# A change to a kernel

A Trainium2 kernel in raw Bass. Each change is traced through the code before it is run; then its result is given, and at the end why.

## The inputs

From the reference program:

~~~python
D_MODEL = 1024
BATCH = 1
SEQ = 2048
DEPTH = 1
GRID_W = 64
CTX_LEN = 256
N_BRANCH = 4
BR_W = D_MODEL // 4
HEAD_DIM = 64
N_HEADS = BR_W // HEAD_DIM
CHUNK = 128
NA_ROWS = 8
NA_COLS = 16
LORA_W = 64
LORA_A = 64
RW_IN = 3 * BR_W + LORA_W + LORA_A
POOL_WINDOWS = (2, 4, 8, 16)
EPS = 1e-6
GN_EPS = 64e-5
IN_COLS = 10 * BR_W + RW_IN + N_BRANCH * D_MODEL
SEGMENTS = (("gm_u", BR_W), ("gm_v", BR_W), ("gm_g", BR_W),
            ("na_q", BR_W), ("na_k", BR_W), ("na_v", BR_W), ("na_g", BR_W),
            ("rw_in", RW_IN), ("rw_g", BR_W),
            ("pl_p", BR_W), ("pl_g", BR_W),
            ("merge", N_BRANCH * D_MODEL))
kernel_name = "hybrid_gmlp_natten_rwkv7_pool_dit"
_drawn_inputs = setup_inputs
def setup_inputs(seed: int = 0) -> dict:
    key = jax.random.key(seed)
    ks = jax.random.split(key, 32)
    f32 = jnp.float32
    def nrm(k, shape, s):
        return jax.random.normal(k, shape, f32) * s
    L, D, H, N = DEPTH, D_MODEL, N_HEADS, HEAD_DIM
    return {
        "x": nrm(ks[0], (BATCH, SEQ, D), 1.0),
        "c": nrm(ks[1], (BATCH, D), 1.0),
        "ctx": nrm(ks[2], (BATCH, CTX_LEN, D), 1.0),
        "c_ctx": nrm(ks[3], (D,), 1.0),
        "ada_w": nrm(ks[4], (L, D, 3 * D), 0.5 * D ** -0.5),
        "ada_b": nrm(ks[5], (L, 3 * D), 0.02),
        "norm_g": 1.0 + nrm(ks[6], (L, D), 0.05),
        "w_in": nrm(ks[7], (L, D, IN_COLS), D ** -0.5),
        "gm_ln_g": 1.0 + nrm(ks[8], (L, H, N), 0.05),
        "gm_ln_b": nrm(ks[9], (L, H, N), 0.02),
        "gm_ws": nrm(ks[10], (L, H, CHUNK, CHUNK), CHUNK ** -0.5),
        "gm_bs": 1.0 + nrm(ks[11], (L, H, CHUNK), 0.05),
        "na_rpb": nrm(ks[12], (L, H, 2 * NA_ROWS - 1, 2 * NA_COLS - 1), 0.1),
        "rw_mu": jax.random.uniform(ks[13], (L, RW_IN), f32, 0.0, 1.0),
        "rw_w0": jax.random.uniform(ks[14], (L, 2, BR_W), f32, -6.0, -1.0),
        "rw_w2": nrm(ks[15], (L, 2, LORA_W, BR_W), 0.1),
        "rw_a0": nrm(ks[16], (L, 2, BR_W), 0.1),
        "rw_a2": nrm(ks[17], (L, 2, LORA_A, BR_W), 0.1),
        "rw_kk": 0.85 + nrm(ks[18], (L, BR_W), 0.05),
        "rw_ka": 1.0 + nrm(ks[19], (L, BR_W), 0.05),
        "rw_rk": nrm(ks[20], (L, H, N), 0.1),
        "rw_gn_g": 1.0 + nrm(ks[21], (L, BR_W), 0.05),
        "rw_gn_b": nrm(ks[22], (L, BR_W), 0.02),
        "pl_w": nrm(ks[23], (L, H, N, N), N ** -0.5),
        "pl_scale": 1.0 + nrm(ks[24], (L, BR_W), 0.1),
        "w_br": nrm(ks[25], (L, N_BRANCH, BR_W, D), BR_W ** -0.5),
        "w_out": nrm(ks[26], (L, D, D), D ** -0.5),
        "final_g": 1.0 + nrm(ks[27], (D,), 0.05),
    }
def setup_inputs(seed=0):
    import zlib
    import numpy as np
    out = dict(_drawn_inputs(seed))
    spreads = {}
    factors = {'ctx': 3.475,
     'c_ctx': 2.74,
     'ada_b': 3.502,
     'norm_g': 3.258,
     'gm_ln_g': 22.473,
     'gm_ln_b': 50.59,
     'gm_bs': 21.47,
     'na_rpb': 200.0,
     'rw_w2': 6.31,
     'rw_a0': 8.0,
     'rw_kk': 199.707,
     'rw_ka': 4.63,
     'rw_gn_g': 51.897,
     'rw_gn_b': 200.0,
     'pl_scale': 16.559}
    for name, (base, spread) in spreads.items():
        noise = np.random.default_rng([zlib.crc32(name.encode()), seed]).standard_normal(out[name].shape)
        drawn = base * np.exp(spread * noise) if base else spread * noise
        out[name] = __import__('jax').numpy.asarray(drawn.astype(out[name].dtype))
    for name, factor in factors.items():
        out[name] = (out[name] * factor).astype(out[name].dtype)
    return out
~~~

## The kernel

This version passes the check below. Parts that the changes do not touch are left out, as marked.

~~~python
import numpy as np
import concourse.bass as bass
from concourse import mybir
from contextlib import ExitStack
F32 = mybir.dt.float32
F32R = mybir.dt.float32r
ALU = mybir.AluOpType
ACT = mybir.ActivationFunctionType
AX = mybir.AxisListType
P = 128
D = 1024
KT = D // P
CTX = 256
SEQ = 2048
NT = CTX + SEQ
BLK = 512
NB = SEQ // BLK
# ... lines 18 to 23 left out
GRID = 64
NDR = 15
# ... lines 26 to 28 left out
    return nc.Fori(first, end, engines=bass.OrderedEngineSet([eng.engine]), hint_back_edge=True)
class Signal:
    def __init__(self, ctx, nc, name):
        self.sem = ctx.enter_context(nc.semaphore(name))
# ... lines 33 to 41 left out
def front_stage(nc, t, s):
# ... lines 43 to 51 left out
    with ExitStack() as ctx:
        sb = lambda name, shape, dt=F32: ctx.enter_context(nc.sbuf_tensor(name, shape, dt))
        sem = lambda name: ctx.enter_context(nc.semaphore(name))
# ... lines 55 to 58 left out
        wh, wl = sb("w_hi", [P, 7, 4, P], F32R), sb("w_lo", [P, 7, 4, P], F32R)
# ... lines 60 to 72 left out
        ps = ctx.enter_context(nc.psum_tensor("proj_ps", [P, 8, BLK], F32))
# ... lines 74 to 86 left out
        w_sum, w_hi, w_lo, p_done = sem("w_sums"), sem("w_hi_ready"), sem("w_lo_ready"), sem("products_done")
        ev, gated, c_ev = sem("evicted"), sem("gates_done"), sem("ctx_evicted")
        stored = [sem(n) for n in ("z_11_stored", "z_21_stored", "z_22_stored", "z_12_stored")]
# ... lines 90 to 92 left out
        V, A, T, G = nc.vector, nc.scalar, nc.tensor, nc.gpsimd
# ... lines 94 to 102 left out
        def _(sp):
# ... lines 104 to 106 left out
            def reload(q, turn, at):
                sp.wait_ge(w_lo, turn * 7 + (7 + {A11: 4, A21: 5, A22: 6, A12: 7}[q]))
                load_raw(q, at)
            def store(q, col, half, n, gates):
# ... lines 111 to 113 left out
                sp.dma_start(to.rearrange("a p t -> p (a t)"), zs[:, q, :]).then_inc(stored[q], 16)
# ... lines 115 to 156 left out
            def single(half, after):
# ... lines 158 to 163 left out
                sp.sem_inc(stored[Z21], 16)
                sp.sem_inc(stored[Z22], 16)
            for i, name in enumerate(("c", "c_ctx")):
                src = t["c"].rearrange("a (k p) -> p (a k)", p=P) if i == 0 else t["c_ctx"].rearrange("(k p) -> p k", p=P)
                sp.dma_start(cc[:, i, :], src).then_inc(c_in, 16)
# ... lines 169 to 173 left out
            for j in range(4):
                sp.dma_start(ada[:, 2 * j:2 * j + 2, :], w[:, 2 * j:2 * j + 2, 0:2 * D]).then_inc(ada_in[j], 16)
# ... lines 176 to 209 left out
            for q in range(4):
                sp.wait_ge(stored[q], 16 * 2 * NTURN)
# ... lines 212 to 221 left out
        def _(act):
            def mean_square(n, x, at):
                A.activation(junk, x, ACT.Square, accum_out=ss[:, at:at + 1]).then_inc(sq_done, 1)
                act.wait_ge(sq_done, n + 1)
                A.activation(rt[:, at:at + 1], ss[:, at:at + 1], ACT.Sqrt, bias=s["eps"][:], scale=1.0 / D).then_inc(rms_done, 1)
# ... lines 227 to 246 left out
            def split_w(turn, i):
                q = W_SOURCE[i]
                if not is_turn(turn, 0):
                    act.wait_ge(p_done, turn * 7 + (i - 6))
                if i in (0, 2, 5):
                    act.wait_ge(raw_in[q], turn * 16 + 16)
                else:
                    act.wait_ge(w_sum, turn * 4 + {1: 2, 3: 4, 4: 4, 6: 4}[i])
                A.copy(wh[:, i, :, :], raw[:, q, :, :]).then_inc(w_hi, 1)
# ... lines 256 to 273 left out
            A.activation(s["mod"][:, 1, 2 * KT:3 * KT], cc[:, 0, :], ACT.Silu).then_inc(silu_c, 1)
            act.wait_ge(sc_zero, 1)
            A.activation(sc[:, :, 0:2].rearrange("p k s -> p s k"), cc[:], ACT.Silu).then_inc(silu_c, 1)
# ... lines 277 to 370 left out
        def _(dve):
# ... lines 372 to 401 left out
            def split_w(turn, i):
                dve.wait_ge(w_hi, turn * 7 + (i + 1))
                V.tensor_tensor(wl[:, i, :, :], raw[:, W_SOURCE[i], :, :], wh[:, i, :, :].bitcast(F32), ALU.subtract).then_inc(w_lo, 1)
            def evict(turn, n):
# ... lines 406 to 408 left out
                if q is not None and not is_turn(turn, 0):
                    dve.wait_ge(stored[q], turn * 16)
# ... lines 411 to 439 left out
            def single(half):
# ... lines 441 to 449 left out
                for q in (Z11, Z12):
                    dve.wait_ge(stored[q], turn * 16)
# ... lines 452 to 616 left out
        def _(pe):
# ... lines 618 to 628 left out
            def product(turn, i, fresh=None, c=None):
                pe.wait_ge(w_lo, turn * 7 + (i + 1))
# ... lines 631 to 656 left out
            def single(half):
                turn = half * NTURN + SINGLE
                pe.wait_ge(w_lo, turn * 7 + 7)
# ... lines 660 to 704 left out
class Results:
    def __init__(self, ctx, nc, name, results):
        self.sem = ctx.enter_context(nc.semaphore(name))
# ... lines 708 to 715 left out
    def after(self, eng, turn, result):
        eng.wait_ge(self.sem, turn * self.each + self.at[result])
# ... lines 718 to 723 left out
NC_ALL = NT // CH
# ... lines 725 to 727 left out
def recurrence_local_stage(nc, t, s, chain):
    with ExitStack() as ctx:
        sb = lambda name, shape, dt=F32: ctx.enter_context(nc.sbuf_tensor(name, shape, dt))
        sem = lambda name: ctx.enter_context(nc.semaphore(name))
# ... lines 732 to 743 left out
        MB, MK = sb("m_b", [P, 2, 2, 2, 2, 2, CH]), sb("m_k", [P, 2, 2, 2, 2, CH])
# ... lines 745 to 753 left out
        par = sb("rw_params", [P, 7, 2])
# ... lines 755 to 759 left out
        ps = ctx.enter_context(nc.psum_tensor("rw_ps", [P, 8, BLK], F32))
# ... lines 761 to 797 left out
        def _(sp):
# ... lines 799 to 807 left out
            sp.dma_start(par[:, 0, :], row(t["rw_kk"])).then_inc(consts_in, 16)
            sp.dma_start(par[:, 1, :], row(t["rw_ka"])).then_inc(consts_in, 16)
            sp.dma_start(par[:, 2, :], t["rw_rk"].rearrange("l (m h) n -> (h n) (l m)", h=2)).then_inc(consts_in, 16)
            for d in range(2):
                sp.dma_start(par[:, 3 + d, :], row(t["rw_w0"][:, d, :])).then_inc(consts_in, 16)
                sp.dma_start(par[:, 5 + d, :], row(t["rw_a0"][:, d, :])).then_inc(consts_in, 16)
# ... lines 814 to 831 left out
            src = pad[:].rearrange("r (a c) -> r a c", a=1).to_broadcast([4 * NDR, GRID, 2 * GRID - 1])
            sp.dma_start(t["rpbPad"][:, :, 0:2 * GRID - 1], src).then_inc(pad_out, 16)
# ... lines 834 to 843 left out
        def _(pool):
# ... lines 845 to 878 left out
            def unit(n, d, nxt):
                mb = MB[:, d].rearrange("p q g m a t -> p (q g m) a t")[:, :, 0, :]
# ... lines 881 to 886 left out
        V, A, T = nc.vector, nc.scalar, nc.tensor
# ... lines 888 to 892 left out
        def _(dve):
# ... lines 894 to 914 left out
            def decay(n, d):
# ... lines 916 to 919 left out
                if d:
                    end = chunks(L[:])[:, :, CH - 1:CH].to_broadcast([P, 8, CH])
# ... lines 922 to 951 left out
                done(V.scalar_tensor_tensor(chunks(AR[:, d, 0, :, :]), chunks(kk[:]), -1.0, padded(d, d), ALU.mult, ALU.mult), "A")
# ... lines 953 to 1045 left out
        def _(act):
            act.wait_ge(consts_set.sem, 8)
            def scaled(n):
# ... lines 1049 to 1348 left out
def recurrence_stage(nc, t, s):
    with ExitStack() as ctx:
        chain = {"P": ctx.enter_context(nc.sbuf_tensor("chunk_p", [P, 2, NC_ALL, 2, CH], F32)),
                 "Q": ctx.enter_context(nc.sbuf_tensor("chunk_q", [P, 2, NC_ALL, 2, CH], F32)),
                 "tot": ctx.enter_context(nc.sbuf_tensor("chunk_decay", [P, 2, NC_ALL, 2], F32)),
                 "centre": ctx.enter_context(nc.sbuf_tensor("head_centre", [P, P], F32))}
        recurrence_local_stage(nc, t, s, chain)
        recurrence_chain_stage(nc, t, s, chain)
def recurrence_chain_stage(nc, t, s, chain):
    with ExitStack() as ctx:
        sb = lambda name, shape, dt=F32: ctx.enter_context(nc.sbuf_tensor(name, shape, dt))
        sem = lambda name: ctx.enter_context(nc.semaphore(name))
        CL, CC, NCK = SEQ // CH, CTX // CH, BLK // P
        AHEAD, EACH, STEPS, NK = 2, 8, NC_ALL - 2, 2 * NCK * 2
        assert STEPS == AHEAD + EACH * NB
        S = sb("states", [P, CL + 1, 2, 2, CH])
# ... lines 1365 to 1374 left out
        ps = ctx.enter_context(nc.psum_tensor("chain_ps", [P, 8, BLK], F32))
        p_done, s_done = sem("state_products"), sem("states_done")
        ada_in, ada_b_in, gate_ps, gate_row, gsc_set = (sem(n) for n in ("ada_gate_in", "ada_gate_bias_in", "gate_products", "gate_row_set", "silu_c_set"))
        w_in, bias_in, gn_in = sem("gm_w_in"), sem("gm_bias_in"), sem("gn_in")
        wt_ps, wt_set, wsum_ps, bias_set = (sem(n) for n in ("gm_w_turned", "gm_w_set", "gm_w_sums", "gm_bias_set"))
        v_in, ug_in, g_in, y_in, b_in, out_stored = ([sem(f"{n}{i}") for i in range(2)] for n in ("gm_v_in", "gm_ug_in", "g_in", "rw_y_in", "rw_bonus_in", "out_stored"))
# ... lines 1381 to 1399 left out
        V, A, T, G = nc.vector, nc.scalar, nc.tensor, nc.gpsimd
# ... lines 1401 to 1414 left out
        def _(sp):
# ... lines 1416 to 1438 left out
            def load_gates(b):
# ... lines 1440 to 1442 left out
                sp.dma_start(gin[:, b % 2, 4:6, :], t["bonusT"][:, :, lat].rearrange("m p t -> p m t")).then_inc(b_in[b % 2], 16)
                sp.dma_start(rg[:, b % 2, :, :], z(T_RG, cols(b))).then_inc(b_in[b % 2], 16)
            def load_ada(n):
                if n:
                    sp.wait_ge(gate_ps, n)
                src = t["ada_w"].rearrange("l (k p) n -> p (l k) n", p=P)[:, 2 * n:2 * n + 2, 2 * D:3 * D]
                sp.dma_start(ada[:], src).then_inc(ada_in, 16)
            def store(m, b, n):
                sp.dma_start(t["branchT"][m:m + 2, :, b * BLK:(b + 1) * BLK].rearrange("m p t -> p m t"), gout[:, n % 2]).then_inc(out_stored[n % 2], 16)
            load_v(0)
            sp.dma_start(wraw, t["gm_ws"].rearrange("l g p q -> p (l g) q")).then_inc(w_in, 16)
# ... lines 1454 to 1462 left out
            sp.dma_start(ada_bias[:], t["ada_b"].rearrange("l (m p) -> p (l m)", p=P)[:, 2 * KT:3 * KT]).then_inc(ada_b_in, 16)
# ... lines 1464 to 1494 left out
            for i in range(2):
                sp.wait_ge(out_stored[i], 16 * NB)
# ... lines 1497 to 1517 left out
        def _(pe):
# ... lines 1519 to 1545 left out
            def gate(n, i):
# ... lines 1547 to 1555 left out
            pe.wait_ge(w_in, 16)
# ... lines 1557 to 1630 left out
        def _(act):
# ... lines 1632 to 1649 left out
            def gates(b):
                act.wait_ge(b_in[b % 2], 32 * (b // 2 + 1))
# ... lines 1652 to 1684 left out
        def _(dve):
# ... lines 1686 to 1704 left out
            def scaled(b, p):
# ... lines 1706 to 1722 left out
            V.tensor_copy(gsc[:, :, 0], s["mod"][:, 1, 2 * KT:3 * KT]).then_inc(gsc_set, 1)
# ... lines 1724 to 1781 left out
            dve.wait_ge(gate_ps, NB)
# ... lines 1783 to 1794 left out
            dve.wait_ge(gate_ps, NB + 1)
            by_block = ps[:, 5, 2 * P:4 * P].rearrange("p (m j q) -> p j m q", m=2, q=32)
            V.tensor_tensor(s["mod"][:, 0, 2 * KT:3 * KT].rearrange("p (j m) -> p j m", m=2), by_block[:, :, :, 0],
                            ada_bias[:].rearrange("p (j m) -> p j m", m=2), ALU.add)
def attention_stage(nc, t, s):
    ROWS, KR, BAND = SEQ // GRID, 8, 8 * GRID
    PADW = 2 * GRID - 1
    KEYS = BAND + CTX
    with ExitStack() as ctx:
        sb = lambda name, shape, dt=F32: ctx.enter_context(nc.sbuf_tensor(name, shape, dt))
        sem = lambda name: ctx.enter_context(nc.semaphore(name))
# ... lines 1806 to 1816 left out
        EDGE = 8
        pp, s2, s4, s8 = (s["wo_rows"][:, n * (SEQ + 2 * EDGE):(n + 1) * (SEQ + 2 * EDGE)] for n in range(4))
        dd, pg = sb("pool_diff", [P, 2, SEQ]), v[:, :, 0:SEQ]
        edge = sb("pool_edge", [P, 2, 2, EDGE])
# ... lines 1821 to 1827 stand in the diff
        silu_done, v_turned, v_copied, q_scaled = sem("na_silu"), sem("v_turned"), sem("v_copied"), sem("q_scaled")
        row = lambda name, r: Results(ctx, nc, name, r)
        fs, fp = row("front_scalar", ["e0", "e1"]), row("front_products", ["S"])
        fv = row("front_vector", ["b0", "n0", "b1", "n1"])
# ... lines 1832 to 1838 stand in the diff
        half = lambda h: slice(h * CH, (h + 1) * CH)
        side = lambda p, h: h if p == 0 else 1 - h
        EDGES = [r for r in range(ROWS) if r < 4 or r > ROWS - 4]
        def place(r):
            start = min(max(r - 4, 0), ROWS - KR)
# ... lines 1844 to 1846 left out
        valid = lambda r: 0 <= r < ROWS
        STEPS = range(ROWS + 3)
        PARTS = ((0, 16), (16, 28), (28, ROWS))
        @block.sync
        def _(sp):
            lat = slice(Z_LAT, Z_LAT + SEQ)
            z = lambda a, c: t["zT"][a:a + 2, :, c].rearrange("m p t -> p m t")
            sp.dma_start(v[:, :, 0:CTX], z(T_V, slice(Z_CTX, Z_CTX + CTX))).then_inc(loads["v"], 16)
            sp.dma_start(v[:, :, CTX:NT], z(T_V, lat)).then_inc(loads["v"], 16)
            for p in range(2):
                for h in range(2):
                    src = bass.AP(tensor=t["rpbPad"].tensor, offset=(2 * p + h) * NDR * GRID * 2 * GRID + GRID - 1,
                                  ap=[[PADW, GRID], [GRID * 2 * GRID, NDR], [1, GRID]])
                    sp.dma_start(bias[half(side(p, h)), p, :].rearrange("q (r c) -> q r c", c=GRID), src).then_inc(bias_in, 16)
            sp.dma_start(k[:, :, 0:CTX], z(T_K, slice(Z_CTX, Z_CTX + CTX))).then_inc(loads["k"], 16)
# ... lines 1862 to 1866 left out
            sp.dma_start(pp[:, EDGE:EDGE + SEQ], t["zT"][T_PP, :, lat]).then_inc(pool_in, 16)
            sp.dma_start(t["gateRow"].rearrange("(k p) -> p k", p=P), s["mod"][:, 0, 2 * KT:3 * KT]).then_inc(gate_out, 16)
            sp.wait_ge(v_turned, 17)
            sp.dma_start(pg, z(T_PG, lat)).then_inc(pg_in, 16)
            sp.wait_ge(plw_set, 1)
            for g in range(4):
                sp.dma_start(plw[half(g % 2), g // 2, half(g % 2)], t["pl_w"][0, g, :, :]).then_inc(plw_in, 16)
            sp.dma_start(pls[:], t["pl_scale"].rearrange("l (m p) -> p (l m)", p=P)).then_inc(plw_in, 16)
            sp.wait_ge(diff_set, 1)
            sp.dma_start(pp[:, EDGE:EDGE + SEQ], t["zT"][T_PP + 1, :, lat]).then_inc(pool_in, 16)
            for first, end in PARTS:
                if first == PARTS[1][0]:
                    sp.wait_ge(gate_out, 16)
                    fp.after(sp, D // GRID - 1, "S")
                    sp.dma_start(q[:, 0, 0:D], t["gateRow"].rearrange("(a d) -> a d", a=1).to_broadcast([P, D])).then_inc(gate_in, 16)
# ... lines 1882 to 1887 stand in the diff
                    for h in range(2):
                        sp.dma_start(t["branchT"][2 + p, half(h), c], ng[half(p), side(p, h), c]).then_inc(stored, 16)
            for b in range(NB):
# ... lines 1891 to 1898 stand in the diff
            pool.wait_ge(bias_in, 16 * 4)
            for h in range(2):
                w = bias[half(h), :, :].rearrange("p m (r c) -> p (m r) c", c=GRID)
# ... lines 1902 to 1911 left out
            for r in (2, 3):
                fv.after(pool, r - 2, "b1")
                set_window(r)
            pool.wait_ge(v_turned, 17)
            nc.gpsimd.memset(plw, 0.0).then_inc(plw_set, 1)
            estep.step(pool, nc.gpsimd.memset(edge[:], 1.0))
            for g, w in enumerate((2, 4, 8, 16)):
# ... lines 1919 to 1921 left out
                for i in range(EDGE - (r - 1), EDGE):
                    estep.step(pool, nc.gpsimd.memset(edge[half(g % 2), g // 2, 1, i:i + 1], w / (r + EDGE - i)))
# ... lines 1924 to 1929 left out
            for p in range(2):
# ... lines 1931 to 1943 left out
                pool.sem_inc(diff_set, 1)
# ... lines 1945 to 1948 left out
        def _(act):
# ... lines 1950 to 1955 left out
            for cols in (slice(0, BLK), slice(BLK, SEQ)):
                A.activation(q[:, :, cols], q[:, :, cols], ACT.Copy, scale=CH ** -0.5).then_inc(q_scaled, 1)
            def exps(r, p):
                fv.after(act, r, f"n{p}")
# ... lines 1960 to 1969 left out
            for n in STEPS:
# ... lines 1971 to 1974 left out
                if valid(n):
                    exps(n, 1)
                if n == 1:
# ... lines 1978 to 1984 stand in the diff
                x = st[:, r % 4, p, :]
                fp.after(dve, r, "S")
                if r >= 1:
                    fs.after(dve, r - 1, f"e{p}")
                fv.own(dve, r, V.tensor_tensor_reduce(out=sall[:, p, :], in0=ps[:, 2 * p:2 * p + 2, :].rearrange("p b k -> p (b k)")[:, 0:KEYS],
                                                      in1=wins[:, window(r), p, :], scale=1.0, scalar=-3e38, op0=ALU.add, op1=ALU.max,
                                                      accum_out=x[:, 0:1]), f"b{p}")
                fv.done(V.tensor_scalar(x[:, 1:2], x[:, 0:1], -1.0, None, ALU.mult), f"n{p}")
            dve.wait_ge(wins_zero, 1)
            for n in STEPS:
                if valid(n - 3):
# ... lines 1996 to 2000 left out
                    bvg.done(V.tensor_tensor(cols, ps[:, 7, BR:BR + P].rearrange("c (h q) -> c h q", h=2), cols, ALU.mult), "g")
                if valid(n):
                    order = [0, 1, 4, 2, 3] + list(range(ROWS - 3, ROWS))
# ... lines 2004 to 2017 left out
                if SCALED <= n < SCALED + KT:
                    if n == SCALED:
                        dve.wait_ge(gate_in, 16)
                        dve.wait_ge(s["wo_in"], 16 * KT)
# ... lines 2022 to 2029 stand in the diff
                    last = V.scalar_tensor_tensor(gate, ps[:, 2 * (b % 2) + p, :], pls[:, p:p + 1], gate, ALU.mult, ALU.mult)
                last.then_inc(pl_out, 1)
        @block.tensor
        def _(pe):
# ... lines 2034 to 2044 left out
            def scores(r):
                start = place(r)[0]
                pe.wait_ge(q_scaled, 1 if (r + 1) * GRID <= BLK else 2)
                if r >= 1:
                    fv.after(pe, r - 1, "b1")
# ... lines 2050 to 2054 left out
                fp.done(last, "S")
# ... lines 2056 to 2065 left out
            def values(r):
# ... lines 2067 to 2069 left out
                if r >= 1:
                    bvg.after(pe, r - 1, "g")
                for p in range(2):
                    for j in range(6):
                        rows = ve[:, j - 4, :] if j >= 4 else vo[:, start // 2 + j, :] if odd else ve[:, 2 + start // 2 + j, :]
                        for h in range(2):
                            hd = side(p, h)
# ... lines 2077 to 2082 stand in the diff
                if valid(n - 2):
# ... lines 2084 to 2101 stand in the diff
        sb = lambda name, shape, dt=F32: ctx.enter_context(nc.sbuf_tensor(name, shape, dt))
        sem = lambda name: ctx.enter_context(nc.semaphore(name))
        def split(name, shape):
            with ExitStack() as under:
# ... lines 2106 to 2124 stand in the diff
        x_in, fg_in = [sem("xr_in0"), sem("xr_in1")], sem("final_g_in")
        stored = [sem("out_stored0"), sem("out_stored1")]
        vec = Results(ctx, nc, "out_vector", ["res", "rec", "norm"])
        sca = Results(ctx, nc, "out_scalar", ["ss", "rt"])
        end_v, end_a = Signal(ctx, nc, "last_rows_vector"), Signal(ctx, nc, "last_rows_scalar")
        block = ctx.enter_context(nc.Block())
# ... lines 2131 to 2177 stand in the diff
                        load_x(4 * n)
                        load_x(4 * n + 1)
                load_x(4 * n + 2)
                load_x(4 * n + 3)
# ... lines 2182 to 2188 stand in the diff
                A.copy(b_hi[:, i % 2, :, :], br[:, i % 2, :, :]).then_inc(b_h, 1)
            def rows(g):
                vec.after(act, g, "res")
                sca.own(act, g, A.activation(ps[:, g % 4, :, :].rearrange("p b d -> p (b d)"), xr[:, g % 2, :], ACT.Square,
                                             accum_out=ss[:, g % 2:g % 2 + 1]), "ss")
                sca.own(act, g, A.activation(rt[:, g % 2:g % 2 + 1], ss[:, g % 2:g % 2 + 1], ACT.Sqrt, bias=s["eps"][:], scale=1.0 / D), "rt")
            def store(g):
                vec.after(act, g, "norm")
                act.dma_start(o_rows[g], xr[:, g % 2, :]).then_inc(stored[g % 2], 16)
            split_w(0, 0)
# ... lines 2199 to 2216 stand in the diff
                    split_b(n, 2)
                    split_b(n, 3)
                for p in range(NP):
# ... lines 2220 to 2222 left out
                    A.copy(pair(y_hi, p), pair(y, p)).then_inc(y_h, 1)
                if n + 1 < NB:
                    split_b(n + 1, 0)
                    split_b(n + 1, 1)
# ... lines 2227 to 2233 left out
            for b in range(2):
# ... lines 2235 to 2237 left out
                end_a.mark(A.activation(rt[:, b:b + 1], sums[b], ACT.Sqrt if b else ACT.Identity, bias=rt[:, 0:1] if b else s["eps"][:], scale=1.0 / D))
                act.wait_ge(end_a.sem, 2 * b + 2)
            act.wait_ge(end_v.sem, 4)
            act.dma_start(o_rows[NTT - 1], xr[:, 1, :]).then_inc(stored[1], 16)
            for par in range(2):
                act.wait_ge(stored[par], 16 * NTT // 2)
        @block.vector
        def _(dve):
            def split_w(i, h):
                dve.wait_ge(w_h, 2 * i + h + 1)
                V.tensor_tensor(w_part(w_lo, i, h), w_part(w, i, h), plain(w_part(w_hi, i, h)), ALU.subtract).then_inc(w_l, 1)
            def split_b(n, i):
                dve.wait_ge(b_h, 4 * n + i + 1)
                V.tensor_tensor(b_lo[:, i % 2, :, :], br[:, i % 2, :, :], plain(b_hi[:, i % 2, :, :]), ALU.subtract).then_inc(b_l, 1)
# ... lines 2252 to 2254 left out
            def split_y(n, p):
                dve.wait_ge(y_h, 4 * n + p + 1)
                V.tensor_tensor(pair(y_lo, p), pair(y, p), plain(pair(y_hi, p)), ALU.subtract).then_inc(y_l, 1)
            def multiply(n, i, p):
                dve.wait_ge(gate_in[p][i % 2], 32 * n + 16 * (i // 2) + 16)
                dve.wait_ge(units, 16 * n + 4 * i + p + 1)
                to = gate[:, p, :, :] if i else pair(y, p)
                V.tensor_tensor(to, gate[:, p, :, :], ps[:, p, :, :], ALU.mult).then_inc(gated, 1)
            def add(n, i, p):
# ... lines 2264 to 2266 left out
                V.tensor_tensor(pair(y, p), pair(y, p), gate[:, p, :, :], ALU.add).then_inc(added, 1)
# ... lines 2268 to 2273 left out
                sca.after(dve, g, "rt")
                vec.own(dve, g, V.reciprocal(rs[:, g % 2:g % 2 + 1], rt[:, g % 2:g % 2 + 1]), "rec")
                vec.own(dve, g, V.scalar_tensor_tensor(xr[:, g % 2, :], xr[:, g % 2, :], rs[:, g % 2:g % 2 + 1], fg[:], ALU.mult, ALU.mult), "norm")
# ... lines 2277 to 2282 stand in the diff
                        multiply(n, i, p)
                        if i:
# ... lines 2285 to 2293 stand in the diff
                split_y(n, 3)
                if n == 0:
                    for k in range(KT):
                        split_wo(k)
                if n + 1 < NB:
                    split_b(n + 1, 0)
                    split_b(n + 1, 1)
# ... lines 2301 to 2309 left out
            for b in range(2):
                cols = slice(b * BLK, (b + 1) * BLK)
# ... lines 2312 to 2316 left out
            dve.wait_ge(end_a.sem, 4)
            end_v.step(dve, V.reciprocal(rs[:, 1:2], rt[:, 1:2]))
            end_v.step(dve, V.scalar_tensor_tensor(xr[:, 1, :], xr[:, 1, :], rs[:, 1:2], fg[:], ALU.mult, ALU.mult))
# ... lines 2320 to 2327 stand in the diff
                    pe.wait_ge(gated, 16 * n + 4 * i - 3 + p)
                elif n:
                    sca.after(pe, 4 * n - 4 + p, "ss")
                for c in range(2):
                    cols = slice((2 * p + c) * P, (2 * p + c + 1) * P)
                    for k in range(2):
                        o, hi, lo = ps[:, p, c, :], w_hi[:, i, k, cols], w_lo[:, i, k, cols]
                        T.matmul(o, hi, b_hi[:, i % 2, k, :], start=(k == 0), stop=False)
                        T.matmul(o, hi, b_lo[:, i % 2, k, :], start=False, stop=False)
                        last = T.matmul(o, lo, b_hi[:, i % 2, k, :], start=False, stop=(k == 1))
                last.then_inc(units, 1)
            def tile_upper(q):
                rows = slice(q * P, (q + 1) * P)
                pe.wait_ge(gated, 13 + q)
                for k in range(KT):
# ... lines 2343 to 2345 left out
                    for b in range(2):
                        T.matmul(ps[:, q, b, :], y_hi[:, k, rows], wo_hi[:, k, b * BLK:(b + 1) * BLK], start=(k == 0), stop=False)
                        T.matmul(ps[:, q, b, :], y_lo[:, k, rows], wo_hi[:, k, b * BLK:(b + 1) * BLK], start=False, stop=False)
            def tile_lower(q):
                for k in range(KT):
# ... lines 2351 to 2354 left out
            def tile(n, q):
                rows = slice(q * P, (q + 1) * P)
                pe.wait_ge(gated, 16 * n + 13 + q)
                if (n, q) == (NB - 1, 3):
                    for b in range(2):
                        for k in range(KT):
                            o, cols = ps[:, q, b, :], slice(b * BLK, (b + 1) * BLK)
                            T.matmul(o, y_hi[:, k, rows], wo_hi[:, k, cols], start=(k == 0), stop=False)
                            T.matmul(o, y_hi[:, k, rows], wo_lo[:, k, cols], start=False, stop=False)
                            last = T.matmul(o, y_lo[:, k, rows], wo_hi[:, k, cols], start=False, stop=(k == KT - 1))
                        if b == 0:
                            last.then_inc(first_bank, 1)
                else:
                    for k in range(KT):
                        if q == 0 and k % 2 == 0:
                            pe.wait_ge(y_l, 4 * n + k // 2 + 1)
                        for b in range(2):
                            o, cols = ps[:, q, b, :], slice(b * BLK, (b + 1) * BLK)
                            T.matmul(o, y_hi[:, k, rows], wo_hi[:, k, cols], start=(k == 0), stop=False)
                            T.matmul(o, y_hi[:, k, rows], wo_lo[:, k, cols], start=False, stop=False)
                            last = T.matmul(o, y_lo[:, k, rows], wo_hi[:, k, cols], start=False, stop=(k == KT - 1))
                last.then_inc(tiles, 1)
            for n in range(NB):
                for i in range(4):
                    for p in range(NP):
# ... lines 2380 to 2384 left out
                    tile_lower(1)
                for q in range(2 if n == 0 else 0, 4):
                    tile(n, q)
# ... lines 2388 to 2401 stand in the diff
        "w_br", "w_out", "final_g"]
def hybrid_layer_kernel(nc, t, stages=None):
    with ExitStack() as ctx:
        ctx.enter_context(nc.allow_non_contiguous_dma(reason="parameters as columns"))
        s = {name: ctx.enter_context(nc.sbuf_tensor(name, shape, F32)) for name, shape in (
            ("ident", [P, P]), ("ones", [P, P]), ("heads", [P, P]), ("head_mean", [P, P]), ("eps", [P, 1]), ("gn_eps", [P, 1]),
            ("mod", [P, 2, 24]), ("gscale", [P, 2, KT]))}
        for stage in (stages or STAGES):
            stage(nc, t, s)
SCRATCH = {"zT": (T_END, P, ZPAD), "gT": (2, 2, P, NT), "yT": (2, 2, P, NT),
           "bonusT": (2, P, NT), "branchT": (8, P, SEQ), "rpbPad": (60, GRID, 2 * GRID), "gateRow": (D,), "gatesT": (32, P, SEQ)}
def kernel(**inputs):
# ... lines 2414 to 2425 left out
    t["out"] = nc.dram_tensor("out", (1, SEQ, D), F32, kind="ExternalOutput").ap()
# ... lines 2427 to 2429 left out
~~~

## The check

Each version is built for the chip and then run in the instruction-level simulator with its race detector on. The run must end, and the outputs must be finite and agree with the reference within bounds. A version can fail by a data race, a semaphore race, a deadlock, NaN or inf, wrong values, a read of memory that it has not written, or a refusal by the build. The simulator fills memory that was never written with NaN and refuses most reads of bytes that still belong to an earlier tile.

## Change 1, to the kernel above

~~~diff
--- before.py
+++ after.py
@@ -1821,7 +1821,7 @@
         plw, pls = v[:, :, SEQ:SEQ + P], sb("pool_scale", [P, 2])
         ps = ctx.enter_context(nc.psum_tensor("na_ps", [P, 8, BLK], F32))
         pool_in, pg_in, plw_in, plw_set, diff_set = (sem(n) for n in ("pool_in", "pool_gate_in", "pool_w_in", "pool_w_set", "pool_diff_set"))
-        pl_ps, pl_out, pl_silu, pl_stored = sem("pool_products"), sem("pool_out_ready"), sem("pool_silu"), sem("pool_stored")
+        pl_ps, pl_out, pl_silu, pl_stored = sem("pool_products"), sem("pool_out_ready"), sem("pool_silu"), s["pl_stored"]
         estep, pstep = Signal(ctx, nc, "pool_edge_step"), Signal(ctx, nc, "pool_step")
         loads = {n: sem("na_in_" + n) for n in ("q", "k", "v", "g")}
         bias_in, bias_set, wins_zero, win_set = sem("bias_in"), Signal(ctx, nc, "bias_set"), sem("windows_zero"), sem("window_set")
@@ -1832,7 +1832,7 @@
         bvc, bvr, bvg = row("turned_context", ["PC"]), row("outputs_scaled", ["r", "o"]), row("outputs_gated", ["g"])
         bs = row("back_scalar", ["P0", "P1"])
         bt, bo, bot = row("probs_turned", ["T0", "T1", "TC"]), row("values_done", ["O"]), row("outputs_turned", ["OT"])
-        stored, gate_out, gate_in, scaled = sem("na_stored"), sem("gate_row_out"), sem("gate_rows_in"), sem("wo_scaled")
+        stored, gate_out, gate_in, scaled = s["na_stored"], sem("gate_row_out"), sem("gate_rows_in"), sem("wo_scaled")
         SCALED = 23
         block = ctx.enter_context(nc.Block())
         V, A, T = nc.vector, nc.scalar, nc.tensor
@@ -1882,6 +1882,16 @@
                     sp.wait_ge(diff_set, 2)
                     for m in range(KT):
                         sp.dma_start(s["wo_rows"][:, m * D:(m + 1) * D], t["w_out"][0, m * P:(m + 1) * P, :]).then_inc(s["wo_in"], 16)
+                if end == ROWS:
+                    fp.after(sp, ROWS - 1, "S")
+                    sp.wait_ge(scaled, KT)
+                    load_merge_w(sp, t, s, 0, 0)
+                    load_merge_rows(sp, t, s, 0, 0)
+                    load_merge_gate(sp, t, s, 0, 0, 0)
+                    load_merge_gate(sp, t, s, 0, 0, 1)
+                    load_merge_w(sp, t, s, 0, 1)
+                    load_merge_gate(sp, t, s, 0, 0, 2)
+                    load_merge_gate(sp, t, s, 0, 0, 3)
                 bvg.after(sp, end - 1, "g")
                 c = slice(first * GRID, end * GRID)
                 for p in range(2):
@@ -1891,8 +1901,6 @@
                 sp.wait_ge(pl_out, b + 1)
                 c = slice(b * BLK, (b + 1) * BLK)
                 sp.dma_start(t["branchT"][6:8, :, c].rearrange("m p t -> p m t"), pg[:, :, c]).then_inc(pl_stored, 16)
-            sp.wait_ge(stored, 64 * len(PARTS))
-            sp.wait_ge(pl_stored, 16 * NB)
         @block.gpsimd
         def _(pool):
             nc.gpsimd.memset(wins[:, :, :, BAND:KEYS], 0.0).then_inc(wins_zero, 1)
@@ -1978,7 +1986,9 @@
                     act.wait_ge(loads["g"], 64)
                     A.activation(ng[:], ng[:], ACT.Silu).then_inc(silu_done, 1)
             act.wait_ge(pg_in, 16)
-            A.activation(pg, pg, ACT.Silu).then_inc(pl_silu, 1)
+            for b in range(NB):
+                c = slice(b * BLK, (b + 1) * BLK)
+                A.activation(pg[:, :, c], pg[:, :, c], ACT.Silu).then_inc(pl_silu, 1)
         @block.vector
         def _(dve):
             def front(r, p):
@@ -2022,8 +2032,8 @@
                     rows = s["wo_rows"][:, (n - SCALED) * D:(n - SCALED + 1) * D]
                     V.tensor_tensor(rows, rows, q[:, 0, 0:D], ALU.mult).then_inc(scaled, 1)
             dve.wait_ge(plw_in, 16 * 5)
-            dve.wait_ge(pl_silu, 1)
             for b in range(NB):
+                dve.wait_ge(pl_silu, b + 1)
                 dve.wait_ge(pl_ps, b + 1)
                 for p in range(2):
                     gate = pg[:, p, b * BLK:(b + 1) * BLK]
@@ -2077,6 +2087,16 @@
                             last = T.matmul(ps[half(h), 7, p * CH:(p + 1) * CH], prt[:, r % 2, p, j * P + h * CH:j * P + (h + 1) * CH],
                                             rows[:, p * P + hd * CH:p * P + (hd + 1) * CH], start=(j == 0), stop=(j == 5))
                 bo.done(last, "O")
+            def pool_products(b):
+                if b == 0:
+                    pe.wait_ge(diff_set, 2)
+                    pe.wait_ge(plw_in, 16 * 5)
+                    fv.after(pe, ROWS - 1, "b1")
+                if b >= 2:
+                    pe.wait_ge(pl_out, b - 1)
+                for p in range(2):
+                    last = T.matmul(ps[:, 2 * (b % 2) + p, :], plw[:, p, :], dd[:, p, b * BLK:(b + 1) * BLK], start=True, stop=True)
+                last.then_inc(pl_ps, 1)
             for n in STEPS:
                 if valid(n):
                     scores(n)
@@ -2084,18 +2104,13 @@
                     values(n - 2)
                 if valid(n - 1):
                     turn_probs(n - 1)
+                if n >= ROWS and n < ROWS + 2:
+                    pool_products(n - ROWS)
                 if valid(n - 2):
                     bvr.after(pe, n - 2, "o")
                     bot.done(T.transpose(ps[:, 7, BR:BR + P], on[:], s["ident"][:]), "OT")
-            pe.wait_ge(diff_set, 2)
-            pe.wait_ge(plw_in, 16 * 5)
-            bvg.after(pe, ROWS - 1, "g")
-            for b in range(NB):
-                if b >= 2:
-                    pe.wait_ge(pl_out, b - 1)
-                for p in range(2):
-                    last = T.matmul(ps[:, 2 * (b % 2) + p, :], plw[:, p, :], dd[:, p, b * BLK:(b + 1) * BLK], start=True, stop=True)
-                last.then_inc(pl_ps, 1)
+            pool_products(2)
+            pool_products(3)
 def merge_and_output_stage(nc, t, s):
     NP, NTT = 4, SEQ // P
     with ExitStack() as ctx:
@@ -2106,19 +2121,20 @@
                 rows = under.enter_context(nc.sbuf_tensor(f"{name}_rows", shape, F32))
             lo = sb(f"{name}_lo", shape, F32R)
             return rows, sb(f"{name}_hi", shape, F32R), lo
+        gate, br, w = s["merge_gate"], s["merge_rows"], s["merge_w"]
+        sb("m_gate_place", [P, 4, 2, BLK])
+        b_lo, w_lo = sb("mb_lo", [P, 2, 2, BLK], F32R), sb("mw_lo", [P, 4, 2, D], F32R)
+        y, y_hi, y_lo = split("y", [P, KT, BLK])
+        b_hi, w_hi = sb("mb_hi", [P, 2, 2, BLK], F32R), sb("mw_hi", [P, 4, 2, D], F32R)
         wo, wo_lo = s["wo_rows"][:, 0:KT * D].rearrange("p (k n) -> p k n", k=KT), s["wo_lo"]
         wo_hi = sb("wo_hi", [P, KT, D], F32R)
-        w, w_hi, w_lo = split("mw", [P, 4, 2, D])
-        y, y_hi, y_lo = split("y", [P, KT, BLK])
-        br, b_hi, b_lo = split("mb", [P, 2, 2, BLK])
-        gate = sb("m_gate", [P, 4, 2, BLK])
         xr, fg = sb("x_res", [P, 2, D]), sb("final_g_rows", [P, D])
         ss, rt, rs = sb("out_ss", [P, 2]), sb("out_rt", [P, 2]), sb("out_rs", [P, 2])
         ps = ctx.enter_context(nc.psum_tensor("late_ps", [P, 4, 2, BLK], F32))
-        w_in, w_h, w_l = [sem(f"w_in{i}") for i in range(5)], sem("w_hi_ready"), sem("w_lo_ready")
-        b_in, b_h, b_l = [sem("b_in0"), sem("b_in1")], sem("b_hi_ready"), sem("b_lo_ready")
+        w_in, w_h, w_l = s["w_in"], sem("w_hi_ready"), sem("w_lo_ready")
+        b_in, b_h, b_l = s["rows_in"], sem("b_hi_ready"), sem("b_lo_ready")
         wo_h, wo_l = sem("wo_hi_ready"), sem("wo_lo_ready")
-        gate_in = [[sem(f"gate_in{p}{par}") for par in range(2)] for p in range(NP)]
+        gate_in = s["gate_in"]
         units, gated, added = sem("merge_products"), sem("gated"), sem("y_added")
         y_h, y_l = sem("y_hi_ready"), sem("y_lo_ready")
         tiles, first_bank = sem("out_products"), sem("first_bank_products")
@@ -2131,47 +2147,34 @@
         V, A, T = nc.vector, nc.scalar, nc.tensor
         x_rows = t["x"].rearrange("a (n p) d -> (a n) p d", p=P)
         o_rows = t["out"].rearrange("a (n p) d -> (a n) p d", p=P)
-        w_brs = t["w_br"].rearrange("l i (k p) n -> p (l i) k n", p=P)
         plain = lambda a: a.bitcast(F32)
         pair = lambda a, p: a[:, 2 * p:2 * p + 2, :]
-        w_part = lambda a, i, h: a[:, 0, :, h * BLK:(h + 1) * BLK] if i == 0 else a[:, i, h, :]
+        w_part = lambda a, i, h: a[:, i, :, h * BLK:(h + 1) * BLK]
         @block.sync
         def _(sp):
-            def load_gate(n, i, p):
-                src = t["gatesT"][8 * i + 2 * p:8 * i + 2 * p + 2, :, n * BLK:(n + 1) * BLK]
-                sp.dma_start(gate[:, p, :, :], src.rearrange("m p t -> p m t")).then_inc(gate_in[p][i % 2], 16)
-            def load_b(n, i):
-                src = t["branchT"][2 * i:2 * i + 2, :, n * BLK:(n + 1) * BLK]
-                sp.dma_start(br[:, i % 2, :, :], src.rearrange("m p t -> p m t")).then_inc(b_in[i % 2], 16)
             def load_x(g):
                 if g >= 2:
                     sp.wait_ge(stored[g % 2], g // 2 * 16)
                 sp.dma_start(xr[:, g % 2, :], x_rows[g]).then_inc(x_in[g % 2], 16)
-            def load_w(i):
-                sp.dma_start(w[:, i, :, :], w_brs[:, i, :, :]).then_inc(w_in[i], 16)
-            sp.dma_start(w_part(w, 0, 0), w_brs[:, 0, :, 0:BLK]).then_inc(w_in[0], 16)
-            load_b(0, 0)
-            load_gate(0, 0, 0)
-            load_gate(0, 0, 1)
-            sp.dma_start(w_part(w, 0, 1), w_brs[:, 0, :, BLK:D]).then_inc(w_in[4], 16)
-            load_gate(0, 0, 2)
-            load_gate(0, 0, 3)
-            load_w(1)
-            load_b(0, 1)
+            sp.wait_ge(s["na_stored"], 64 * 3)
+            sp.wait_ge(s["pl_stored"], 16 * NB)
+            load_merge_w(sp, t, s, 1, 0)
+            load_merge_rows(sp, t, s, 0, 1)
+            load_merge_w(sp, t, s, 1, 1)
             for n in range(NB):
                 for i in range(4):
                     for p in range(NP):
                         if p == 3 and (n, i) < (NB - 1, 2):
                             sp.wait_ge(units, 16 * n + 4 * i + 4)
-                            load_b(*((n, i + 2) if i < 2 else (n + 1, i - 2)))
+                            load_merge_rows(sp, t, s, *((n, i + 2) if i < 2 else (n + 1, i - 2)))
                         if (n, i) < (NB - 1, 3):
                             if i:
                                 sp.wait_ge(added, 12 * n + 4 * i - 3 + p)
                             else:
                                 sp.wait_ge(gated, 16 * n + p + 1)
-                            load_gate(*((n, i + 1) if i < 3 else (n + 1, 0)), p)
-                        if n == 0 and i < 2 and p == 1:
-                            load_w(i + 2)
+                            load_merge_gate(sp, t, s, *((n, i + 1) if i < 3 else (n + 1, 0)), p)
+                        if n == 0 and i < 2 and p in (1, 2):
+                            load_merge_w(sp, t, s, i + 2, p - 1)
                     if n == 0 and i == 1:
                         sp.dma_start(fg[:], t["final_g"].rearrange("(a d) -> a d", a=1).to_broadcast([P, D])).then_inc(fg_in, 16)
                     if i == 2:
@@ -2182,7 +2185,7 @@
         @block.scalar
         def _(act):
             def split_w(i, h):
-                act.wait_ge(w_in[4 if (i, h) == (0, 1) else i], 16)
+                act.wait_ge(w_in[i][h], 16)
                 A.copy(w_part(w_hi, i, h), w_part(w, i, h)).then_inc(w_h, 1)
             def split_b(n, i):
                 act.wait_ge(b_in[i % 2], 32 * n + 16 * (i // 2) + 16)
@@ -2199,18 +2202,18 @@
             split_b(0, 0)
             split_w(0, 1)
             split_w(1, 0)
+            split_b(0, 1)
             split_w(1, 1)
-            split_b(0, 1)
             for k in range(0, 4):
                 A.copy(wo_hi[:, k, :], wo[:, k, :]).then_inc(wo_h, 1)
             split_w(2, 0)
+            split_b(0, 2)
             split_w(2, 1)
-            split_b(0, 2)
             for k in range(4, KT):
                 A.copy(wo_hi[:, k, :], wo[:, k, :]).then_inc(wo_h, 1)
             split_w(3, 0)
+            split_b(0, 3)
             split_w(3, 1)
-            split_b(0, 3)
             for n in range(NB):
                 if n:
                     store(4 * n - 1)
@@ -2277,6 +2280,7 @@
             split_w(0, 0)
             split_b(0, 0)
             split_w(0, 1)
+            dve.wait_ge(s["na_stored"], 64 * 3)
             for n in range(NB):
                 for i in range(4):
                     for p in range(NP):
@@ -2285,9 +2289,9 @@
                             add(n, i, p)
                         if n and (i, p) == (0, 1):
                             normalise(4 * n - 1)
-                        if n == 0 and i < 3 and p < 2:
-                            split_w(i + 1, p)
-                        if p == 2 and (i < 3 if n == 0 else i in (1, 2)):
+                        if n == 0 and i < 3 and p != (1 if i else 0) and p < 3 + (i == 0):
+                            split_w(i + 1, 0 if p < 2 else 1)
+                        if p == (1 if i else 2) and (i < 3 if n == 0 else i in (1, 2)):
                             split_b(n, i + 1)
                         if i == 3 and p:
                             split_y(n, p - 1)
@@ -2320,8 +2324,8 @@
         @block.tensor
         def _(pe):
             def unit(n, i, p):
-                if n == 0 and (i == 0 and p % 2 == 0 or p == 0):
-                    pe.wait_ge(w_l, 2 * i + 2 if i else p // 2 + 1)
+                if n == 0 and p % 2 == 0:
+                    pe.wait_ge(w_l, 2 * i + p // 2 + 1)
                 if p == 0:
                     pe.wait_ge(b_l, 4 * n + i + 1)
                 if i:
@@ -2388,14 +2392,31 @@
 def late_stages(nc, t, s):
     EDGE = 8
     with ExitStack() as ctx:
+        sem = lambda name: ctx.enter_context(nc.semaphore(name))
         with ExitStack() as under:
             s["wo_rows"] = under.enter_context(nc.sbuf_tensor("wo_rows", [P, 4 * (SEQ + 2 * EDGE)], F32))
         s["wo_lo"] = ctx.enter_context(nc.sbuf_tensor("wo_lo", [P, KT, D], F32R))
-        with ExitStack() as edges:
-            edges.enter_context(nc.sbuf_tensor("wo_rows_end", [P, 8 * EDGE], F32))
-            s["wo_in"] = ctx.enter_context(nc.semaphore("wo_in"))
-            attention_stage(nc, t, s)
+        ctx.enter_context(nc.sbuf_tensor("wo_rows_end", [P, 8 * EDGE], F32))
+        with ExitStack() as under:
+            s["merge_gate"] = under.enter_context(nc.sbuf_tensor("m_gate", [P, 4, 2, BLK], F32))
+            s["merge_rows"] = under.enter_context(nc.sbuf_tensor("mb_rows", [P, 2, 2, BLK], F32))
+            s["merge_w"] = under.enter_context(nc.sbuf_tensor("mw_rows", [P, 4, 2, D], F32))
+        s["wo_in"] = sem("wo_in")
+        s["gate_in"] = [[sem(f"gate_in{p}{par}") for par in range(2)] for p in range(4)]
+        s["rows_in"] = [sem("b_in0"), sem("b_in1")]
+        s["w_in"] = [[sem(f"w_in{i}{h}") for h in range(2)] for i in range(4)]
+        s["na_stored"], s["pl_stored"] = sem("na_stored"), sem("pool_stored")
+        attention_stage(nc, t, s)
         merge_and_output_stage(nc, t, s)
+def load_merge_gate(sp, t, s, n, i, p):
+    src = t["gatesT"][8 * i + 2 * p:8 * i + 2 * p + 2, :, n * BLK:(n + 1) * BLK]
+    sp.dma_start(s["merge_gate"][:, p, :, :], src.rearrange("m p t -> p m t")).then_inc(s["gate_in"][p][i % 2], 16)
+def load_merge_rows(sp, t, s, n, i):
+    src = t["branchT"][2 * i:2 * i + 2, :, n * BLK:(n + 1) * BLK]
+    sp.dma_start(s["merge_rows"][:, i % 2, :, :], src.rearrange("m p t -> p m t")).then_inc(s["rows_in"][i % 2], 16)
+def load_merge_w(sp, t, s, i, h):
+    src = t["w_br"].rearrange("l i (k p) n -> p (l i) k n", p=P)[:, i, :, h * BLK:(h + 1) * BLK]
+    sp.dma_start(s["merge_w"][:, i, :, h * BLK:(h + 1) * BLK], src).then_inc(s["w_in"][i][h], 16)
 STAGES = (front_stage, recurrence_stage, late_stages)
 _INS = ["x", "c", "ctx", "c_ctx", "ada_w", "ada_b", "norm_g", "w_in", "gm_ln_g", "gm_ln_b", "gm_ws", "gm_bs", "na_rpb",
         "rw_mu", "rw_w0", "rw_w2", "rw_a0", "rw_a2", "rw_kk", "rw_ka", "rw_rk", "rw_gn_g", "rw_gn_b", "pl_w", "pl_scale",
~~~

### Trace

1. Diff in order.
   - Attention: `pl_stored` and `na_stored` come from `s`.
   - Attention SP, last part: seven preloads into merge gate, rows and w; the final store waits go.
   - ACT: the pool gate SiLU is cut into four, and DVE waits `pl_silu` per block.
   - PE: `pool_products` 0 and 1 move into the loop at n=32 and 33, on banks 0-3. The `bvg` wait is replaced by `fv` "b1".
   - Merge: new allocation order, shared semaphores, w loaded by halves, split order changed on ACT and DVE, PE `w_l` waits changed.
   - `late_stages`: early address reservations and three load helpers.

2. Placement. `merge_gate` takes 16 KiB, `merge_rows` 8 and `merge_w` 32, at offsets 0, 16 and 24 KiB. They are released, so attention tensors use the same bytes. In merge, `m_gate_place` (16 KiB), `b_lo` (8) and `w_lo` (32) land on exactly those offsets. So `w_lo` is in place over `w`, and `b_lo` over `br`. `split("y", ...)` follows at 56 KiB.

3. Space. The merge tensors are 16+8+32+16+16+8+32+32+8+4 = 172 KiB = 176128 B. `wo_lo` plus `wo_rows_end` adds 33024, the shared constants 2312 and the small columns 24. The sum is 211488 B against about 212,800 (about 208 KiB). The growth over the old version is the 256 B of `wo_rows_end`, and about 1,300 B remain. It fits.

4. Do the preloads hit live attention data? They cover offsets 0 to 32 KiB. The printed waits are `fp.after(sp, ROWS - 1, "S")`, after which scores no longer read q and k, and `scaled >= 8`, after which `q[:, 0, 0:D]` is dead. Lines 1806-1816, which place the tensors, are left out, so the overlap cannot be confirmed. The waits match q and k lying there.

5. Do removed waits leave stores open? Per part there are 4 stores of 16, so 3 parts give 192 = `64 * 3`; pool gives 64 = `16 * NB`. Merge SP waits for both before `load_merge_w(..., 1, 0)` and before rows (0,1), which read attention's `branchT[2:4]`. DVE waits `na_stored` before writing y. ACT writes only `b_hi[0]` and `w_hi[0]` before it waits on `w_in[1][0]`. Whether those bytes held `ng` or `pg` depends on the left-out placement.

6. Pool products. b=0 writes banks 0 and 1, b=1 banks 2 and 3. Row 31's scores in banks 0-3 are read by DVE up to "b1", which b=0 awaits. In the steady loop `scores(n)` holds banks 0-3 while `turn_probs(n - 1)` is issued, so the transposes must use other banks; values use bank 7. b=2 waits `pl_out >= 1` and b=3 waits `>= 2`, both after the PE loop. DVE reaches b=0 without needing those. No cycle appears. SiLU pieces 1 to 4 match `pl_silu, b + 1`.

7. Merge loads. w_in[i][h] gets 16 each, and the sequence is (0,0),(0,1),(1,0),(1,1), then `p in (1, 2)` with h = p-1 for i+2 = 2, 3. That is each half once. ACT splits w as (0,0),(0,1),(1,0),(1,1),(2,0),(2,1),(3,0),(3,1), so `w_h >= 2 * i + h + 1` is right. Reload of a rows slot waits `units, 16n+4i+4`, after which PE has finished with `b_lo` and `b_hi`.

8. DVE splits of w, run by hand. The prologue does (0,0) and (0,1), so `w_l` = 2. The loop has `if n == 0 and i < 3 and p != (1 if i else 0) and p < 3 + (i == 0): split_w(i + 1, 0 if p < 2 else 1)`.
   - i=0: excluded p is 0 and the limit is p < 4, so p = 1, 2 and 3 all pass. The calls are `split_w(1, 0)`, `split_w(1, 1)` and `split_w(1, 1)` again.
   - i=1: excluded p is 1 and the limit is p < 3, so p=0 gives (2,0) and p=2 gives (2,1).
   - i=2: likewise (3,0) and (3,1).
   Half (1,1) is thus split twice.

9. Does something make the second split harmless? It waits `w_h >= 4`, already met. It computes `w_part(w, 1, 1)` minus `w_hi` into `w_lo`. By step 2, w and `w_lo` are the same bytes, so it now reads the first low part and writes lo - hi, about -hi. It is not idempotent.

10. Is the second write ordered with PE? `unit(0, 1, 2)` waits `w_l >= 2 * 1 + 1 + 1 = 4`, reached by the first (1,1) split at p=2, and `gated >= 1 + 2 = 3`, reached by `multiply(0, 0, 2)`. Its matmuls read `w_lo[:, 1, k, 512:768]`. The second split follows `multiply(0, 0, 3)`, which waits only `units >= 4`, i.e. unit (0,0,3). Nothing makes DVE wait for unit (0,1,2), and nothing makes that unit wait for `w_l` = 5. So the read and the write of the same SBUF bytes are unordered.

11. The excess continues. `w_l` is 5 before `split_w(2, 0)`, yet `unit(0, 2, 0)` waits `w_l >= 5`, meant to signal that very split. DVE issues it only at i=1, p=0, after `multiply(0, 1, 0)`. The unit then has `b_l >= 3` and `gated >= 5` as other gates. DVE's `split_b(0, 2)` comes at i=1, p=1, after `split_w(2, 0)` on DVE's strict FIFO. That narrows this case. For `unit(0, 2, 2)`, `w_l >= 6` is met by (2,0), while (2,1) is issued at i=1, p=2 after `multiply(0, 1, 2)`, whose increment of `gated` to 7 is the unit's other gate. So `w_lo[2, h1]` can be read while being written.

12. Deadlock is excluded here, since the surplus increment only loosens PE's waits. If the run went on, the branch 1 columns read after the second split would nearly cancel, since hi*b plus about -hi*b leaves little: finite wrong values.

13. Weighing. The duplicate `split_w(1, 1)` is certain on every schedule. Its overwrite is unordered with PE's reads in unit (0,1,2), and the unordered access to `w_lo` is met before any output comparison. A data race is forecast first, with wrong values as the consequence behind it.

Verdict before the run: it fails with a data race (chance of passing: 4 in 100).

### Result

The version failed with a data race.

~~~text
RaceCondition: Single-core race (core 0)
READ(mw_rows) without proper synchronization with prior op WRITE(mw_lo) which is DVE instruction #2382, but this READ is only synchronized with DVE instructions through #2377.
Prior Instruction I-20040 : DVE TensorTensor wait:S[w_hi_ready]>=4 out=[dt.float32r@mw_lo_set+2560:[[8192, 128], [1024, 2], [1, 512]]] in=[dt.float32@mw_rows_set+2560:[[8192, 128], [1024, 2], [1, 512]], dt.float32@mw_hi_set+2560:[[8192, 128], [1024, 2], [1, 512]]] op=AluOpType.subtract  update:S[w_lo_ready]++1
Current Instruction I-20047 : DVE TensorTensor wait:S[w_hi_ready]>=4 out=[dt.float32r@mw_lo_set+2560:[[8192, 128], [1024, 2], [1, 512]]] in=[dt.float32@mw_rows_set+2560:[[8192, 128], [1024, 2], [1, 512]], dt.float32@mw_hi_set+2560:[[8192, 128], [1024, 2], [1, 512]]] op=AluOpType.subtract  update:S[w_lo_ready]++1
~~~

## Trying a fix

Step 8 found the fault: at `i == 0` the slots p = 2 and p = 3 both issue `split_w(1, 1)`. The message names exactly that pair, I-20040 and I-20047, with the in-place overlap of step 9. The repair must issue each half once.

~~~diff
--- before.py
+++ after.py
@@ -2290,5 +2290,5 @@
                         if n and (i, p) == (0, 1):
                             normalise(4 * n - 1)
-                        if n == 0 and i < 3 and p != (1 if i else 0) and p < 3 + (i == 0):
+                        if n == 0 and i < 3 and p in ((0, 2) if i else (1, 3)):
                             split_w(i + 1, 0 if p < 2 else 1)
                         if p == (1 if i else 2) and (i < 3 if n == 0 else i in (1, 2)):
~~~

DVE now splits (1,0) at p=1 and (1,1) at p=3 of branch 0, with `split_b(0, 1)` between them as on ACT. That gives 8 increments of `w_l`, matching `2 * i + p // 2 + 1`. `unit(0, 1, 2)` waits for the p=3 split, whose `multiply(0, 0, 3)` needs only an earlier unit, so no cycle forms. The remaining risk is an overlap of preloads or early merge writes with attention tensors on left-out lines. Chance of passing: 87 in 100.

The patched version passed the check.

The run confirms that this single hunk is enough for this check; it does not prove the left-out placements, and the patched version was not run on a chip. The patch cures the fault: DVE splits each half once. It gives up no part of the change. One "only" in the forecast is false: `multiply(0, 0, 3)` also waits through `dve.wait_ge(gate_in[p][i % 2], ...)`, for a gate that SP preloads.

## Why change 1 failed

The deciding rule, from the message, is that DVE's queue order alone does not order a write before a later DVE read of the same bytes. Before the change `i < 3 and p < 2` with `split_w(i + 1, p)` gave each half once.

The Trainium skill's VectorE page says one intervening DVE op removed the stale read, and two stand between here, so the message is stricter. A chip is harmed all the same (not run): blocks n = 1 to 3 multiply with lo - hi.

The trace in hindsight. Step 8 decided it, with step 2's placement, and both hold. Step 9 found the message's own read after write but judged only its value; step 10 named another pair, DVE's second write against PE's read in unit (0,1,2). That pair follows from the printed waits, but the message does not name it. Two details were false without changing the verdict. Step 10's "waits only `units >= 4`" leaves out the same gate wait as the forecast. Step 4's "0 to 32 KiB" includes 20 to 24 KiB, the second slot of `merge_rows`, which the seven preloads do not write. The early `w_l` counts of step 11 (5 and 6) also follow, and the patched version has neither. Steps 4, 5 and 6 rested partly on left-out placement and transpose lines; the patched version keeps those preloads and moved products, so the simulator accepts them, which settles nothing about the chip.

To carry over. When a condition that schedules an in-place split is rewritten, list every (i, p) it admits and the half each maps to: each half must occur exactly once, and the running semaphore count must match the consumer's wait.
